# A change to a kernel

A Trainium2 kernel in raw Bass for eight cores. Each change is traced through the code before it is run; then its result is given, and at the end why.

## The inputs

From the reference program:

~~~python
D_MODEL = 1024
BATCH = 1
SEQ = 1024
DEPTH = 1
MIX_WIDTH = D_MODEL
ATTN_WIDTH = MIX_WIDTH // 2
POOL_WIDTH = MIX_WIDTH - ATTN_WIDTH
N_DIFF_HEADS = 4
DIFF_HEAD_DIM = ATTN_WIDTH // N_DIFF_HEADS // 2
DIFF_V_DIM = 2 * DIFF_HEAD_DIM
POOL_WINDOWS = (2, 4, 8, 16)
N_POOL_GROUPS = len(POOL_WINDOWS)
POOL_GROUP_DIM = POOL_WIDTH // N_POOL_GROUPS
IN_WIDTH = 3 * ATTN_WIDTH + POOL_WIDTH
FF_MULTIPLE = 256
D_FF = ((8 * D_MODEL + 3 * FF_MULTIPLE - 1) // (3 * FF_MULTIPLE)) * FF_MULTIPLE
Q_BLOCK = 128
NORM_EPS = 1e-5
kernel_name = "hymba_diffattn_multiscale_pool_block"
_drawn_inputs = setup_inputs
def setup_inputs(seed: int = 0) -> dict:
    key = jax.random.key(seed)
    ks = jax.random.split(key, 14)
    f32 = jnp.float32
    def nrm(k, shape, fan_in):
        return jax.random.normal(k, shape, f32) * (fan_in ** -0.5)
    def gain(k, shape):
        return 1.0 + 0.02 * jax.random.normal(k, shape, f32)
    return {
        "x": jax.random.normal(ks[0], (BATCH, SEQ, D_MODEL), f32),
        "norm1_g": gain(ks[1], (DEPTH, D_MODEL)),
        "w_in": nrm(ks[2], (DEPTH, D_MODEL, IN_WIDTH), D_MODEL),
        "lam_qk": 0.1 * jax.random.normal(ks[3], (DEPTH, 4, DIFF_HEAD_DIM), f32),
        "subln_g": gain(ks[4], (DEPTH, DIFF_V_DIM)),
        "pool_w": nrm(ks[5], (DEPTH, N_POOL_GROUPS, POOL_GROUP_DIM, POOL_GROUP_DIM), POOL_GROUP_DIM),
        "pool_scale": gain(ks[6], (DEPTH, POOL_WIDTH)),
        "w_out": nrm(ks[7], (DEPTH, MIX_WIDTH, D_MODEL), MIX_WIDTH),
        "norm2_g": gain(ks[8], (DEPTH, D_MODEL)),
        "w_gate": nrm(ks[9], (DEPTH, D_MODEL, D_FF), D_MODEL),
        "w_up": nrm(ks[10], (DEPTH, D_MODEL, D_FF), D_MODEL),
        "w_down": nrm(ks[11], (DEPTH, D_FF, D_MODEL), D_FF),
        "final_g": gain(ks[12], (D_MODEL,)),
    }
def setup_inputs(seed=0):
    import zlib
    import numpy as np
    out = dict(_drawn_inputs(seed))
    spreads = {}
    factors = {'lam_qk': 8.0, 'subln_g': 5.884, 'pool_scale': 5.288, 'norm2_g': 5.004, 'final_g': 2.894}
    for name, (base, spread) in spreads.items():
        noise = np.random.default_rng([zlib.crc32(name.encode()), seed]).standard_normal(out[name].shape)
        drawn = base * np.exp(spread * noise) if base else spread * noise
        out[name] = __import__('jax').numpy.asarray(drawn.astype(out[name].dtype))
    for name, factor in factors.items():
        out[name] = (out[name] * factor).astype(out[name].dtype)
    return out
~~~

## The kernel

This version passes the check below. Parts that the changes do not touch are left out, as marked.

~~~python
import math
from contextlib import ExitStack
import numpy as np
import concourse.bass as bass
from concourse import mybir
F32 = mybir.dt.float32
F32R = mybir.dt.float32r
ALU = mybir.AluOpType
ACT = mybir.ActivationFunctionType
CORES = 8
P = 128
BANK = 512
KIB = 1024
SEQ = D = 1024
HD = 64
H = G = 4
FF = 2816
NT = SEQ // P
KD = D // P
HALF = SEQ // 2
ATTN = H * P
POOL_WINDOWS = (2, 4, 8, 16)
NORM_EPS = 1e-5
LAMBDA_INIT = 0.8 - 0.6 * math.exp(-0.3 * 0)
SCALE = HD ** -0.5
# ... lines 26 to 28 left out
RUNS = 4
RUN = P // RUNS
STRETCH = SEQ // RUNS
HALO = max(POOL_WINDOWS)
SEEN = HALO + RUN
OWN = RUNS * SEEN
OTILE = OWN // 2
SPLIT = 6
FC = 256
NCH = FF // FC
FB = FC // P
GU_SLOTS, DN_SLOTS, DN_HIGH = 5, 4, 3
def hybrid_block(nc, x_all, x_cols, x_own, x_res, w_q, w_k01, w_k23, w_v, w_u, w_out, w_gu, w_dn, g1_col, g2, gf, lam,
                 subln_col, pool_w, pscale_col, q_pos, k_pos, inv_count, out):
    with ExitStack() as ctx:
        def sem(name):
            return ctx.enter_context(nc.semaphore(name))
        def at(name, offset, shape, dt=F32):
            return nc.alloc_sbuf_tensor_at(name, [P, *shape], dt, offset=offset)
        RA = 2 * KIB
        RB = RA + 64 * KIB
        RC = RB + 64 * KIB
        RD = RC + 32 * KIB
        RE = RD + 28 * KIB
        RF = RE + 16 * KIB
        xT_raw = at("xT_raw", RA, [KD, SEQ])
        xT_lo = at("xT_lo", RA, [KD, SEQ], F32R)
        xT_hi = at("xT_hi", RA + 32 * KIB, [KD, SEQ], F32R)
# ... lines 57 to 59 left out
        uT = [at(f"uT{b}", RA + 56 * KIB + b * 1536, [2, OWN]) for b in range(2)]
# ... lines 61 to 65 left out
        hTo = at("hTo", RB + 56 * KIB, [KD, OWN])
# ... lines 67 to 69 left out
        wk01_high = at("wk01_high", RC + 8 * KIB, [KD, 2 * P], F32R)
        wk23_raw = [at(f"wk{h}_raw", RC + 16 * KIB + (h - 2) * 8 * KIB, [KD, P]) for h in (2, 3)]
        wk23_low = [at(f"wk{h}_low", RC + 16 * KIB + (h - 2) * 8 * KIB, [KD, P], F32R) for h in (2, 3)]
        wk23_high = [at(f"wk{h}_high", RC + 20 * KIB + (h - 2) * 8 * KIB, [KD, P], F32R) for h in (2, 3)]
        prob = at("prob", RC, [2, 2, SEQ])
        zT = at("zT", RC + 16 * KIB, [KD, H * P])
        silu_g = at("silu_g", RC + 16 * KIB, [2, FC])
        gated = at("gated", RC + 18 * KIB, [2, FC])
        act_hi = at("act_hi", RC + 20 * KIB, [2, FC], F32R)
        act_lo = at("act_lo", RC + 22 * KIB, [2, FC], F32R)
        a_n = at("a_n", RC + 28 * KIB, [H, P])
        sq_junk = [at("sq_junk0", RD, [D]), at("sq_junk1", RD + 8 * KIB, [D])]
        kpos = at("kpos", RD + 4 * KIB, [SEQ])
        xo_junk_v = at("xo_junk_v", RD + 12 * KIB, [D])
        xo = at("xo", RD + 16 * KIB, [2, D])
        xo_junk = at("xo_junk", RD + 24 * KIB, [D])
        attT_hi = at("attT_hi", RD, [SPLIT, H, P], F32R)
# ... lines 87 to 96 stand in the diff
        h2n = at("h2n", RE, [D])
        h2T_hi = at("h2T_hi", RE + 4 * KIB, [KD, P], F32R)
        h2T_lo = at("h2T_lo", RE + 8 * KIB, [KD, P], F32R)
        y_out = at("y_out", RE + 12 * KIB, [D])
        mask = at("mask", RF, [SEQ])
# ... lines 102 to 109 stand in the diff
        ident = at("ident", RF + 14 * KIB, [P])
        small = [RF + 14 * KIB + 512]
        def tiny(name, n):
            offset, small[0] = small[0], small[0] + 32 * -(-n // 8)
            return at(name, offset, [n])
        g1c, pscale, sub_gain = tiny("g1c", KD), tiny("pscale", G), tiny("sub_gain", 2)
        qpos, mhalf = tiny("qpos", 2), tiny("mhalf", NT)
        lam_sum, lam_exp, neg_lam = tiny("lam_sum", 2), tiny("lam_exp", 2), tiny("neg_lam", 2)
        ss_o, ms_o, rs_o = tiny("ss_o", 2), tiny("ms_o", 2), tiny("rs_o", 2)
        ss_x, ms_x, rs_x = tiny("ss_x", NT), tiny("ms_x", NT), tiny("rs_x", NT)
        smax, nbias, lsum = tiny("smax", 2 * H), tiny("nbias", 2 * H), tiny("lsum", 2 * H)
        eps_l, rl2, l1_lam, cc = tiny("eps_l", H), tiny("rl2", H), tiny("l1_lam", H), tiny("cc", H)
        ss_a, ms_a, sc_a = tiny("ss_a", H), tiny("ms_a", H), tiny("sc_a", H)
        ss_2, ms_2, rs_2 = tiny("ss_2", 2), tiny("ms_2", 2), tiny("rs_2", 2)
        ss_3, ms_3, rs_3 = tiny("ss_3", 3), tiny("ms_3", 3), tiny("rs_3", 2)
        lam_at = -(-small[0] // KIB) * KIB
# ... lines 126 to 133 stand in the diff
        dn_raw = [at(f"dn_raw{i}", o, [FB, D]) for i, o in enumerate(dn_at)]
        dn_low = [at(f"dn_low{i}", o, [FB, D], F32R) for i, o in enumerate(dn_at)]
        gu_high = [at(f"gu_high{i}", o, [KD, 2 * FC], F32R) for i, o in enumerate(gu_hi_at)]
        dn_high = [at(f"dn_high{i}", o, [FB, D], F32R) for i, o in enumerate(dn_hi_at)]
# ... lines 138 to 146 stand in the diff
            return 2 * h + half + 1
        def rooted(t):
            return 1 if t < 4 else 2 if t < 6 else 3
        WO_PARTS = (slice(4, 6), slice(0, 2), slice(2, 4), slice(6, 8))
        LAST_PARTS = (slice(0, HALF), slice(HALF, HALF + 256), slice(HALF + 256, D))
        def out_cols(cols):
            return PS[:, cols.start // BANK, cols.start % BANK:(cols.stop - 1) % BANK + 1]
        def runs(ap):
            return ap.rearrange("p (r n) -> p r n", r=RUNS)
        def u_cols(g):
            return slice(HALO - POOL_WINDOWS[g], SEEN)
        xo_here = [sem(f"xo_here{i}") for i in range(2)]
# ... lines 159 to 165 stand in the diff
        wo_here = [sem(f"wo_here{i}") for i in range(4)]
        gu_here = [[sem(f"gu_here{s}_{i}") for i in range(2)] for s in range(GU_SLOTS)]
        dn_here = [sem(f"dn_here{s}") for s in range(DN_SLOTS)]
        ident_set, mhalf_set, poolc, dvec = sem("ident_set"), sem("mhalf_set"), sem("poolc"), sem("dvec")
        sq_o, sq_o_v, pow_o, xon_ready, xo_mm, hto_a, hto_v = (
# ... lines 171 to 180 stand in the diff
        t_mm, t_hi, t_lo = sem("t_mm"), sem("t_hi"), sem("t_lo")
        z_mm, z_even, z_odd, a_mm = sem("z_mm"), sem("z_even"), sem("z_odd"), sem("a_mm")
        sq_a, sq_a_v, ms_a_ready, pow_a, an_ready, at_mm, at_hi, at_lo = (
            sem("sq_a"), sem("sq_a_v"), sem("ms_a_ready"), sem("pow_a"), sem("an_ready"), sem("at_mm"), sem("at_hi"), sem("at_lo"))
        wo_hi, wo_lo, o_mm = sem("wo_hi"), sem("wo_lo"), sem("o_mm")
        x2_ready, sq_2, pow_2, h2_ready = sem("x2_ready"), sem("sq_2"), sem("pow_2"), sem("h2_ready")
        h2_mm, h2_hi, h2_lo = sem("h2_mm"), sem("h2_hi"), sem("h2_lo")
        gu_hi, gu_lo, dn_hi, dn_lo = sem("gu_hi"), sem("gu_lo"), sem("dn_hi"), sem("dn_lo")
        gu_mm, silu_done, gated_ready, ft_mm, act_hi_ready, act_lo_ready = (
            sem("gu_mm"), sem("silu_done"), sem("gated_ready"), sem("ft_mm"), sem("act_hi_ready"), sem("act_lo_ready"))
        d_mm, y_sum, y_gain, sq_3, pow_3, out_done = (
            sem("d_mm"), sem("y_sum"), sem("y_gain"), sem("sq_3"), sem("pow_3"), sem("out_done"))
        y_ready = [sem(f"y_ready{i}") for i in range(2)]
        def halves(i):
            return slice(i * HALF, (i + 1) * HALF)
        def block_cols(i):
            return slice(i * P, (i + 1) * P)
# ... lines 198 to 201 left out
        def _(sp):
            def load_xt(n):
                k, cols = xt_part(n)
                sp.dma_start(xT_raw[:, k, cols], x_cols[k, :, cols]).then_inc(xt_here[n], 16)
            def load_wk01(i):
                ks = slice(2 * i, 2 * i + 2)
                sp.dma_start(wk01_raw[:, ks, :], w_k01[:, ks, :]).then_inc(wk_here[i], 16)
            def load_wk23(h):
# ... lines 210 to 215 stand in the diff
            load_xt(1)
            load_xt(2)
# ... lines 218 to 247 stand in the diff
                    sp.wait_ge(gu_mm, c - GU_SLOTS + 1)
                for i in range(2):
                    ks = slice(4 * i, 4 * i + 4)
                    sp.dma_start(gu_raw[c % GU_SLOTS][:, ks, :], w_gu[c, :, ks, :]).then_inc(gu_here[c % GU_SLOTS][i], 16)
            def load_dn(c):
                if c >= DN_SLOTS:
                    sp.wait_ge(d_mm, c - DN_SLOTS + 1)
                sp.dma_start(dn_raw[c % DN_SLOTS][:, :, :], w_dn[c]).then_inc(dn_here[c % DN_SLOTS], 16)
            sp.wait_ge(s_read, 2 * H)
# ... lines 257 to 266 stand in the diff
            for c in range(2, NCH):
                if c + 1 < NCH:
                    load_gu(c + 1)
                load_dn(c)
                if c == 2:
                    sp.wait_ge(h2_ready, 2)
                    sp.dma_start(gf_row[:, :], gf.to_broadcast([P, D])).then_inc(gf_here, 16)
            for i in range(2):
                sp.wait_ge(y_ready[i], 1)
                sp.dma_start(out[:, halves(i)], y_out[:, halves(i)]).then_inc(out_done, 16)
            sp.wait_ge(out_done, 32)
        @block.gpsimd
        def _(gp):
# ... lines 280 to 292 left out
            rows = slice(0, OTILE)
# ... lines 294 to 311 left out
        def _(act):
# ... lines 313 to 317 left out
            def high_wk23(h):
                act.wait_ge(wk_here[2 + h], 16)
                nc.scalar.copy(wk23_high[h - 2][:, :, :], wk23_raw[h - 2][:, :, :]).then_inc(wk_hi, 1)
            def high_xt(n):
                k, cols = xt_part(n)
                act.wait_ge(xt_here[n], 16)
                nc.scalar.activation(xT_hi[:, k, cols], xT_raw[:, k, cols], ACT.Copy, scale=g1c[:, k:k + 1]).then_inc(xt_hi, 1)
            def square_x(t):
                act.wait_ge(x_here[t], 16)
                if t >= 2:
                    act.wait_ge(sq_x, t - 1)
                nc.scalar.activation(sq_junk[t % 2][:, :], xn[:, t, :], ACT.Square, accum_out=ss_x[:, t:t + 1]).then_inc(sq_x, 1)
            def high_h(t):
                act.wait_ge(pow_x, rooted(t))
# ... lines 332 to 341 stand in the diff
                    act.wait_ge(nb_ready, i + 1)
                    nc.scalar.activation(prob[:, h % 2, r, :], prob[:, h % 2, r, :], ACT.Exp, bias=nbias[:, i:i + 1],
                                         scale=SCALE, accum_out=lsum[:, i:i + 1]).then_inc(exp_done, 1)
            def high_t(h):
                if h == 0:
                    act.wait_ge(s_mm, 2)
                for b in range(2):
                    act.wait_ge(t_mm, 2 * h + b + 1)
                    blocks = bank(T_BANK + b).rearrange("p (n c) -> p n c", c=P)
                    n = min(SPLIT - 4 * b, 4)
# ... lines 352 to 363 stand in the diff
                for g in range(G):
                    nc.scalar.activation(mix_hi[:, H + g, :], bank(Y_BANK)[:, block_cols(g)], ACT.Copy,
                                         scale=pscale[:, g:g + 1]).then_inc(y_hi, 1)
            act.wait_ge(g1_here, 16)
            high_wk01(0)
            high_xt(0)
            high_xt(1)
            high_xt(2)
# ... lines 372 to 423 stand in the diff
                if i == 3:
                    act.wait_ge(y_mm, 1)
                nc.scalar.copy(wo_high[:, WO_PARTS[i], :], wo_raw[:, WO_PARTS[i], :]).then_inc(wo_hi, 1)
            def high_gu(c, i):
                ks = slice(4 * i, 4 * i + 4)
# ... lines 429 to 433 left out
                nc.scalar.copy(gu_high[c % 2][:, ks, :], gu_raw[c % GU_SLOTS][:, ks, :]).then_inc(gu_hi, 1)
# ... lines 435 to 452 left out
            for h in range(2):
                nc.scalar.activation(a_n[:, h, :], bank(A_BANK + h)[:, 0:P], ACT.Square,
                                     accum_out=ss_a[:, h:h + 1]).then_inc(sq_a, 1)
            high_gu(0, 1)
            act.wait_ge(at_mm, 1)
            nc.scalar.activation(mix_hi[:, 0:H, :], bank(AT_BANK).rearrange("p (h c) -> p h c", c=P), ACT.Copy,
                                 scale=sub_gain[:, 0:1]).then_inc(at_hi, 1)
# ... lines 460 to 496 left out
            for i, cols in enumerate(LAST_PARTS):
                act.wait_ge(y_sum, i + 1)
                nc.scalar.activation(h2n[:, cols], x2[:, cols], ACT.Square, scale=D ** -0.5,
                                     accum_out=ss_3[:, i:i + 1]).then_inc(sq_3, 1)
# ... lines 501 to 504 left out
        def _(ve):
# ... lines 506 to 515 left out
            def low_wk23(h):
                ve.wait_ge(wk_hi, 3 + h)
                nc.vector.tensor_tensor(wk23_low[h - 2][:, :, :], wk23_raw[h - 2][:, :, :],
                                        wk23_high[h - 2][:, :, :].bitcast(F32), ALU.subtract).then_inc(wk_lo, 1)
            def low_xt(n):
                k, cols = xt_part(n)
                ve.wait_ge(xt_hi, n + 1)
                nc.vector.scalar_tensor_tensor(out=xT_lo[:, k, cols], in0=xT_raw[:, k, cols], scalar=g1c[:, k:k + 1],
                                               in1=xT_hi[:, k, cols].bitcast(F32), op0=ALU.mult,
                                               op1=ALU.subtract).then_inc(xt_lo, 1)
            def low_h(t):
                ve.wait_ge(hn_hi, t + 1)
                nc.vector.scalar_tensor_tensor(out=xn_lo[:, t, :], in0=xn[:, t, :], scalar=rs_x[:, t:t + 1],
                                               in1=xn_hi[:, t, :].bitcast(F32), op0=ALU.mult,
                                               op1=ALU.subtract).then_inc(hn_lo, 1)
            def late_h(t):
# ... lines 532 to 545 stand in the diff
                first = HALO - w + 2
                ve.wait_ge(u_ready, g + 1)
                link(nc.vector.tensor_tensor(win[0][:, :, first:SEEN], u[:, :, first:SEEN], u[:, :, first - 1:SEEN - 1], ALU.add))
                a, reach = 0, 2
                while reach < w:
                    first += reach
                    link(nc.vector.tensor_tensor(win[1 - a][:, :, first:SEEN], win[a][:, :, first:SEEN],
# ... lines 553 to 556 left out
                nc.vector.tensor_tensor(runs(resid[:, g, :]), mean, u[:, :, HALO:SEEN], ALU.subtract).then_inc(res_ready, 1)
                ve.wait_ge(res_ready, g + 1)
            def mask_max(h):
                ve.wait_ge(s_mm, h + 1)
                if h >= 2:
                    ve.wait_ge(t_mm, 2 * (h - 1))
                for r in range(2):
                    i = 2 * h + r
                    nc.vector.tensor_tensor_reduce(
                        out=prob[:, h % 2, r, :],
                        in0=PS[:, S_BANK + 2 * r:S_BANK + 2 * r + 2, :].rearrange("p b n -> p (b n)"),
                        in1=mask[:, :], scale=1.0, scalar=LOWEST, op0=ALU.add, op1=ALU.max,
                        accum_out=smax[:, i:i + 1]).then_inc(s_read, 1)
                    ve.wait_ge(s_read, i + 1)
                    nc.vector.tensor_scalar(nbias[:, i:i + 1], smax[:, i:i + 1], -SCALE, None, ALU.mult).then_inc(nb_ready, 1)
            def combine(h):
                ve.wait_ge(exp_done, 2 * h + 1)
                link(nc.vector.tensor_scalar(l1_lam[:, h:h + 1], lsum[:, 2 * h:2 * h + 1], neg_lam[:, 0:1], None, ALU.mult))
                ve.wait_ge(exp_done, 2 * h + 2)
                link(nc.vector.reciprocal(rl2[:, h:h + 1], lsum[:, 2 * h + 1:2 * h + 2]))
                link(nc.vector.tensor_tensor(cc[:, h:h + 1], rl2[:, h:h + 1], l1_lam[:, h:h + 1], ALU.mult))
                for b in range(2):
                    nc.vector.scalar_tensor_tensor(out=prob[:, h % 2, 0, halves(b)], in0=prob[:, h % 2, 1, halves(b)],
                                                   scalar=cc[:, h:h + 1], in1=prob[:, h % 2, 0, halves(b)], op0=ALU.mult,
                                                   op1=ALU.add).then_inc(att_ready, 1)
            def low_t(h):
                for b in range(2):
                    n = min(SPLIT - 4 * b, 4)
                    ve.wait_ge(t_hi, 3 * h + (3 if b else 1))
                    blocks = bank(T_BANK + b).rearrange("p (n c) -> p n c", c=P)[:, 0:n, :]
                    nc.vector.tensor_tensor(attT_lo[:, 4 * b:4 * b + n, h, :], blocks,
                                            attT_hi[:, 4 * b:4 * b + n, h, :].bitcast(F32), ALU.subtract).then_inc(t_lo, 1)
            low_wk01(0)
            low_xt(0)
            low_xt(1)
            low_xt(2)
# ... lines 593 to 665 stand in the diff
            ve.wait_ge(inv_here, 16)
            pooling(0)
            pooling(1)
            def low_wo(i):
                ve.wait_ge(wo_hi, i + 1)
                nc.vector.tensor_tensor(wo_low[:, WO_PARTS[i], :], wo_raw[:, WO_PARTS[i], :],
                                        wo_high[:, WO_PARTS[i], :].bitcast(F32), ALU.subtract).then_inc(wo_lo, 1)
# ... lines 673 to 694 left out
            for h in range(2, H):
                nc.vector.tensor_tensor_reduce(out=h2n[:, block_cols(h)], in0=a_n[:, h, :], in1=a_n[:, h, :],
                                               scale=1.0, scalar=0.0, op0=ALU.mult, op1=ALU.add,
                                               accum_out=ss_a[:, h:h + 1]).then_inc(sq_a_v, 1)
# ... lines 699 to 773 left out
        def _(pe):
            def three(dst, a_hi, a_lo, b_hi, b_lo, start, stop):
                nc.tensor.matmul(dst, a_hi, b_hi, start=start, stop=False)
                nc.tensor.matmul(dst, a_hi, b_lo, start=False, stop=False)
                return nc.tensor.matmul(dst, a_lo, b_hi, start=False, stop=stop)
            def two_halves(banks, a_hi, a_lo, b_hi, b_lo, start, stop):
                for a, b, first, last in ((a_hi, b_hi, start, False), (a_hi, b_lo, False, False), (a_lo, b_hi, False, stop)):
                    mm = [nc.tensor.matmul(bank(banks + i), a, b[:, halves(i)], start=first, stop=last) for i in range(2)]
# ... lines 782 to 785 left out
            def transpose_own():
                pe.wait_ge(xon_ready, 2)
                for b in range(4):
                    for i in range(2):
                        for a in range(2):
                            c0 = i * OWN + a * OTILE
                            tr = nc.tensor.transpose(bank(XO_BANK + b)[:, c0:c0 + OTILE], xo[0:OTILE, a, block_cols(2 * b + i)],
                                                     ident[0:OTILE, 0:OTILE])
                    tr.then_inc(xo_mm, 1)
            def first_keys():
                four = [(h, half) for h in range(2) for half in range(2)]
                for half in range(2):
                    pe.wait_ge(wk_hi, 1)
                    pe.wait_ge(xt_hi, half + 1)
# ... lines 800 to 802 left out
                pe.wait_ge(wk_lo, 1)
                for h, half in four:
                    nc.tensor.matmul(bank(K_BANK[h, half]), wk01_low[:, 0, block_cols(h)], xT_hi[:, 0, halves(half)],
                                     start=False, stop=False)
                pe.wait_ge(xt_lo, 2)
                for h, half in four:
# ... lines 809 to 814 stand in the diff
                        mm = three(bank(K_BANK[h, half]), wk01_high[:, k, block_cols(h)], wk01_low[:, k, block_cols(h)],
# ... lines 816 to 863 stand in the diff
                    for i in range(4):
# ... lines 865 to 879 stand in the diff
                pe.wait_ge(pool_here, 32)
                for g in range(G):
                    mm = nc.tensor.matmul(bank(Y_BANK)[:, block_cols(g)], pw[:, g, :], resid[:, g, :], start=True, stop=True)
                mm.then_inc(y_mm, 1)
# ... lines 884 to 911 stand in the diff
            def att_h(d):
                dst = bank(d % 2).rearrange("p (h q) -> p h q", h=H)
                for kb in range(NT):
                    if d == 0:
                        if kb % 4 == 0:
                            pe.wait_ge(t_lo, 2 * (H - 1) + kb // 4 + 1)
                        if kb < SPLIT:
                            pe.wait_ge(hn_lo, kb + 1)
                        else:
                            pe.wait_ge(hn_late, kb - SPLIT + 1)
# ... lines 922 to 926 left out
                    else:
                        mm = nc.tensor.matmul(dst[:, :, q0:P], xn[:, kb, ds], attT_late[:, kb - SPLIT, :, q0:P],
                                              start=False, stop=kb == NT - 1)
                mm.then_inc(z_mm, 1)
            def values(d):
                z_copied(d)
                for h in range(H):
                    mm = nc.tensor.matmul(bank(A_BANK + h)[:, 0:P], zT[:, d, block_cols(h)], wv[:, d, block_cols(h)],
# ... lines 935 to 1053 left out
    rows = lay(x)[0]
# ... lines 1055 to 1101 left out
~~~

## The check

Each version is built for the chip and then run in the instruction-level simulator with its race detector on. The run must end, and the outputs must be finite and agree with the reference within bounds. A version can fail by a data race, a semaphore race, a deadlock, NaN or inf, wrong values, a read of memory that it has not written, or a refusal by the build. The simulator fills memory that was never written with NaN and refuses most reads of bytes that still belong to an earlier tile.

## Change 1, to the kernel above

~~~diff
--- before.py
+++ after.py
@@ -87,10 +87,8 @@
         attT_late = at("attT_late", RD + 12 * KIB, [NT - SPLIT, H, P])
         attT_lo = at("attT_lo", RD + 16 * KIB, [SPLIT, H, P], F32R)
         x2 = at("x2", RD + 24 * KIB, [D])
-        k_at = [RD, RD + 8 * KIB, RC + 16 * KIB, RC + 24 * KIB]
-        kT_f = [at(f"kT_f{h}", o, [SEQ]) for h, o in enumerate(k_at)]
-        kT_lo = [at(f"kT_lo{h}", o, [SEQ], F32R) for h, o in enumerate(k_at)]
-        kT_hi = [at(f"kT_hi{h}", o + 4 * KIB, [SEQ], F32R) for h, o in enumerate(k_at)]
+        k_at = [RD, RD + 4 * KIB, RC + 16 * KIB, RC + 20 * KIB]
+        kT = [at(f"kT{h}", o, [SEQ]) for h, o in enumerate(k_at)]
         wq = at("wq", RE, [H, KD, P])
         wu = [at(f"wu{g}", RE + g * 4 * KIB, [KD, P]) for g in range(G)]
         wv = at("wv", RE, [KD, ATTN])
@@ -102,8 +100,7 @@
         g2_row = at("g2_row", RF, [D])
         gf_row = at("gf_row", RF, [D])
         rs_row = at("rs_row", RF + 4 * KIB, [SEQ])
-        qT_hi = at("qT_hi", RF + 8 * KIB, [H, P], F32R)
-        qT_lo = at("qT_lo", RF + 10 * KIB, [H, P], F32R)
+        qT = at("qT", RF + 8 * KIB, [H, P])
         mix_hi = at("mix_hi", RF + 4 * KIB, [KD, P], F32R)
         mix_lo = at("mix_lo", RF + 8 * KIB, [KD, P], F32R)
         inv_cnt = at("inv_cnt", RF + 12 * KIB, [G, P])
@@ -126,8 +123,8 @@
         lam_in = at("lam_in", lam_at, [4, HD])
         lam_pr = at("lam_pr", lam_at + KIB, [2, HD])
         gu_at = [RC, RB, RB + 16 * KIB, RA, RA + 16 * KIB]
-        dn_at = [RD, RD + 8 * KIB, RA + 32 * KIB, RA + 40 * KIB]
-        gu_hi_at = [RB + 32 * KIB, RB + 48 * KIB]
+        dn_at = [RB + 56 * KIB, RB + 48 * KIB, RA + 32 * KIB, RA + 40 * KIB]
+        gu_hi_at = [RB + 32 * KIB, RD]
         dn_hi_at = [RD + 16 * KIB, RA + 48 * KIB, RA + 56 * KIB]
         gu_raw = [at(f"gu_raw{i}", o, [KD, 2 * FC]) for i, o in enumerate(gu_at)]
         gu_low = [at(f"gu_low{i}", o, [KD, 2 * FC], F32R) for i, o in enumerate(gu_at)]
@@ -138,9 +135,9 @@
         PS = ctx.enter_context(nc.psum_tensor("PS", [P, 8, BANK], F32))
         def bank(b):
             return PS[:, b, :]
-        K_BANK = {(0, 0): 0, (0, 1): 1, (1, 0): 2, (1, 1): 3, (2, 0): 7, (2, 1): 4, (3, 0): 7, (3, 1): 4}
-        XO_BANK, Q_BANK, RS_BANK, S_BANK, T_BANK = 4, 4, 5, 0, 5
-        U_BANK = (7, 4)
+        K_BANK = {(0, 0): 0, (0, 1): 1, (1, 0): 2, (1, 1): 3, (2, 0): 4, (2, 1): 5, (3, 0): 4, (3, 1): 5}
+        XO_BANK, Q_BANK, S_BANK, T_BANK = 4, 6, 0, 6
+        RS_BANK, U_BANK = (7, 5), (4, 5)
         Y_BANK, AT_BANK, A_BANK, H2_BANK, GU_BANK, FT_BANK = 7, 6, 2, 6, 2, 4
         WARM_BANK = 7
         def k_done(h, half):
@@ -159,7 +156,7 @@
         x_here = [sem(f"x_here{t}") for t in range(NT)]
         xt_here = [sem(f"xt_here{n}") for n in range(KD + 1)]
         g1_here, consts_here, pool_here, inv_here = sem("g1_here"), sem("consts_here"), sem("pool_here"), sem("inv_here")
-        wq_here = [sem(f"wq_here{i}") for i in range(2)]
+        wq_here = [sem(f"wq_here{h}") for h in range(H)]
         wu_here = [sem(f"wu_here{g}") for g in range(G)]
         wk_here = [sem(f"wk_here{i}") for i in range(6)]
         wv_here, x2_here, g2_here, gf_here = sem("wv_here"), sem("x2_here"), sem("g2_here"), sem("gf_here")
@@ -171,10 +168,9 @@
             sem("sq_o"), sem("sq_o_v"), sem("pow_o"), sem("xon_ready"), sem("xo_mm"), sem("hto_a"), sem("hto_v"))
         sq_x, pow_x, rs_mm, rs_row_ready = sem("sq_x"), sem("pow_x"), sem("rs_mm"), sem("rs_row_ready")
         xt_hi, xt_lo, hn_hi, hn_lo, hn_late = sem("xt_hi"), sem("xt_lo"), sem("hn_hi"), sem("hn_lo"), sem("hn_late")
-        q_mm, qt_hi, qt_lo, u_mm, u_ready = sem("q_mm"), sem("qt_hi"), sem("qt_lo"), sem("u_mm"), sem("u_ready")
+        q_mm, qt_ready, u_mm, u_ready = sem("q_mm"), sem("qt_ready"), sem("u_mm"), sem("u_ready")
         lam_ready, lam_a, mask_ready = sem("lam_ready"), sem("lam_a"), sem("mask_ready")
-        wk_hi, wk_lo, k_mm, kt_f, kt_hi, kt_lo = (
-            sem("wk_hi"), sem("wk_lo"), sem("k_mm"), sem("kt_f"), sem("kt_hi"), sem("kt_lo"))
+        wk_hi, wk_lo, k_mm, kt_ready = sem("wk_hi"), sem("wk_lo"), sem("k_mm"), sem("kt_ready")
         s_mm, s_read, nb_ready, exp_done, att_ready = (
             sem("s_mm"), sem("s_read"), sem("nb_ready"), sem("exp_done"), sem("att_ready"))
         res_ready, y_mm, y_hi, y_lo = sem("res_ready"), sem("y_mm"), sem("y_hi"), sem("y_lo")
@@ -210,6 +206,8 @@
                 sp.dma_start(wk23_raw[h - 2][:, :, :], w_k23[h - 2]).then_inc(wk_here[2 + h], 16)
             def load_x(t):
                 sp.dma_start(xn[:, t, :], x_all[t * P:(t + 1) * P, :]).then_inc(x_here[t], 16)
+            def load_wq(h):
+                sp.dma_start(wq[:, h, :, :], w_q[:, h, :, :]).then_inc(wq_here[h], 16)
             sp.dma_start(g1c[:, :], g1_col).then_inc(g1_here, 16)
             load_wk01(0)
             load_xt(0)
@@ -218,30 +216,31 @@
             for i in range(1, 4):
                 load_wk01(i)
                 load_xt(2 * i + 1)
-                if i == 3:
-                    for j in range(2):
-                        sp.dma_start(xo[0:OTILE, j, :], x_own[j * OTILE:(j + 1) * OTILE, :]).then_inc(xo_here[j], 16)
                 load_xt(2 * i + 2)
-            for i in range(2):
-                sp.dma_start(wq[:, 2 * i:2 * i + 2, :, :], w_q[:, 2 * i:2 * i + 2, :, :]).then_inc(wq_here[i], 16)
+            for j in range(2):
+                sp.dma_start(xo[0:OTILE, j, :], x_own[j * OTILE:(j + 1) * OTILE, :]).then_inc(xo_here[j], 16)
             load_wk23(2)
             for t in range(NT):
                 load_x(t)
-            load_wk23(3)
+            load_wq(0)
+            sp.dma_start(kpos[:, :], k_pos.to_broadcast([P, SEQ])).then_inc(consts_here, 16)
+            sp.dma_start(qpos[:, 0:1], q_pos).then_inc(consts_here, 16)
             sp.dma_start(lam_in[:, :, :], lam.to_broadcast([P, 4, HD])).then_inc(consts_here, 16)
             sp.dma_start(sub_gain[:, 1:2], subln_col).then_inc(consts_here, 16)
-            sp.dma_start(qpos[:, 0:1], q_pos).then_inc(consts_here, 16)
-            sp.dma_start(kpos[:, :], k_pos.to_broadcast([P, SEQ])).then_inc(consts_here, 16)
+            load_wq(1)
+            load_wk23(3)
+            load_wq(2)
+            load_wq(3)
             sp.dma_start(inv_cnt[:, :, :], inv_count.to_broadcast([P, G, P])).then_inc(inv_here, 16)
             sp.dma_start(pscale[:, :], pscale_col).then_inc(pool_here, 16)
             sp.dma_start(pw[:, :, :], pool_w).then_inc(pool_here, 16)
-            sp.wait_ge(q_mm, 1)
             for g in range(G):
+                sp.wait_ge(q_mm, g + 1)
                 sp.dma_start(wu[g][:, :, :], w_u[:, g, :, :]).then_inc(wu_here[g], 16)
             sp.wait_ge(k_mm, 2 * H)
             for i in range(4):
                 sp.dma_start(wo_raw[:, WO_PARTS[i], :], w_out[:, WO_PARTS[i], :]).then_inc(wo_here[i], 16)
-            sp.wait_ge(u_mm, 2)
+            sp.wait_ge(u_mm, G)
             sp.dma_start(wv[:, :, :], w_v).then_inc(wv_here, 16)
             def load_gu(c):
                 if c >= GU_SLOTS:
@@ -257,10 +256,11 @@
             sp.dma_start(g2_row[:, :], g2.to_broadcast([P, D])).then_inc(g2_here, 16)
             sp.wait_ge(t_mm, 2 * H)
             load_gu(0)
+            sp.wait_ge(y_mm, 1)
+            load_dn(0)
             sp.wait_ge(z_mm, KD)
             sp.dma_start(x2[:, :], x_res).then_inc(x2_here, 16)
             load_gu(1)
-            load_dn(0)
             load_gu(2)
             load_dn(1)
             sp.wait_ge(o_mm, 2)
@@ -332,10 +332,10 @@
                 nc.scalar.activation(xn_hi[:, t, :], xn[:, t, :], ACT.Copy, scale=rs_x[:, t:t + 1]).then_inc(hn_hi, 1)
             def copy_rs(i):
                 act.wait_ge(rs_mm, i + 1)
-                nc.scalar.copy(rs_row[:, halves(i)], bank(RS_BANK + i)).then_inc(rs_row_ready, 1)
-            def high_kt(h, half):
-                act.wait_ge(kt_f, k_done(h, half))
-                nc.scalar.copy(kT_hi[h][:, halves(half)], kT_f[h][:, halves(half)]).then_inc(kt_hi, 1)
+                nc.scalar.copy(rs_row[:, halves(i)], bank(RS_BANK[i])).then_inc(rs_row_ready, 1)
+            def copy_q(h):
+                act.wait_ge(q_mm, h + 1)
+                nc.scalar.copy(qT[:, h, :], bank(Q_BANK)[:, block_cols(h)]).then_inc(qt_ready, 1)
             def exps(h):
                 for r in range(2):
                     i = 2 * h + r
@@ -352,12 +352,12 @@
                     nc.scalar.copy(attT_hi[:, 4 * b:4 * b + n, h, :], blocks[:, 0:n, :]).then_inc(t_hi, 1)
                     if n < 4:
                         nc.scalar.copy(attT_late[:, :, h, :], blocks[:, n:4, :]).then_inc(t_hi, 1)
-            def copy_u(b):
-                act.wait_ge(u_mm, b + 1)
-                for i in range(2):
-                    seen = u_cols(2 * b + i)
-                    nc.scalar.copy(runs(uT[b][:, i, :])[:, :, seen],
-                                   runs(bank(U_BANK[b])[:, i * OWN:(i + 1) * OWN])[:, :, seen]).then_inc(u_ready, 1)
+            def copy_u(g):
+                act.wait_ge(u_mm, g + 1)
+                b, i = divmod(g, 2)
+                seen = u_cols(g)
+                nc.scalar.copy(runs(uT[b][:, i, :])[:, :, seen],
+                               runs(bank(U_BANK[b])[:, i * OWN:(i + 1) * OWN])[:, :, seen]).then_inc(u_ready, 1)
             def high_y():
                 act.wait_ge(y_mm, 1)
                 act.wait_ge(pool_here, 32)
@@ -372,52 +372,47 @@
             for i in range(1, 4):
                 high_wk01(i)
                 high_xt(2 * i + 1)
-                if i == 3:
-                    act.wait_ge(xo_here[0], 16)
-                    nc.scalar.activation(xo_junk[0:OTILE, :], xo[0:OTILE, 0, :], ACT.Square,
-                                         accum_out=ss_o[0:OTILE, 0:1]).then_inc(sq_o, 1)
                 high_xt(2 * i + 2)
+            act.wait_ge(xo_here[0], 16)
+            nc.scalar.activation(xo_junk[0:OTILE, :], xo[0:OTILE, 0, :], ACT.Square,
+                                 accum_out=ss_o[0:OTILE, 0:1]).then_inc(sq_o, 1)
+            high_wk23(2)
+            for t in range(4):
+                square_x(t)
             for b in range(2):
                 act.wait_ge(xo_mm, b + 1)
                 for i in range(2):
                     k = 2 * b + i
                     nc.scalar.activation(hTo[:, k, :], bank(XO_BANK + b)[:, i * OWN:(i + 1) * OWN], ACT.Copy,
                                          scale=g1c[:, k:k + 1]).then_inc(hto_a, 1)
-            high_wk23(2)
-            for t in range(6):
+            for t in range(4, NT):
                 square_x(t)
-            act.wait_ge(q_mm, 1)
-            nc.scalar.copy(qT_hi[:, :, :], bank(Q_BANK).rearrange("p (h c) -> p h c", c=P)).then_inc(qt_hi, 1)
-            square_x(6)
             high_h(0)
-            square_x(7)
-            high_h(1)
             copy_rs(0)
             copy_rs(1)
-            high_kt(0, 0)
-            high_kt(0, 1)
-            high_wk23(3)
-            high_kt(1, 0)
-            high_kt(1, 1)
+            copy_q(0)
+            high_h(1)
             act.wait_ge(lam_ready, 1)
             nc.scalar.activation(lam_exp[:, :], lam_sum[:, :], ACT.Exp).then_inc(lam_a, 1)
+            copy_q(1)
+            exps(0)
+            high_wk23(3)
             high_h(2)
-            exps(0)
-            high_kt(2, 0)
-            high_kt(2, 1)
+            exps(1)
+            copy_q(2)
+            copy_q(3)
             high_h(3)
             high_t(0)
-            exps(1)
             high_h(4)
-            high_kt(3, 0)
-            high_kt(3, 1)
             exps(2)
+            high_h(5)
             high_t(1)
-            high_h(5)
             copy_u(0)
             exps(3)
+            copy_u(1)
+            copy_u(2)
             high_t(2)
-            copy_u(1)
+            copy_u(3)
             high_t(3)
             def high_wo(i):
                 act.wait_ge(wo_here[i], 16)
@@ -532,14 +527,10 @@
                 ve.wait_ge(pow_x, rooted(t))
                 nc.vector.tensor_scalar(xn[:, t, :], xn[:, t, :], rs_x[:, t:t + 1], None, ALU.mult).then_inc(hn_late, 1)
             def scaled_kt(h, half):
-                ve.wait_ge(k_mm, k_done(h, half if h < 2 else 1))
+                ve.wait_ge(k_mm, k_done(h, half))
                 ve.wait_ge(rs_row_ready, half + 1)
-                nc.vector.tensor_tensor(kT_f[h][:, halves(half)], bank(K_BANK[h, half]), rs_row[:, halves(half)],
-                                        ALU.mult).then_inc(kt_f, 1)
-            def low_kt(h, half):
-                ve.wait_ge(kt_hi, k_done(h, half))
-                nc.vector.tensor_tensor(kT_lo[h][:, halves(half)], kT_f[h][:, halves(half)],
-                                        kT_hi[h][:, halves(half)].bitcast(F32), ALU.subtract).then_inc(kt_lo, 1)
+                nc.vector.tensor_tensor(kT[h][:, halves(half)], bank(K_BANK[h, half]), rs_row[:, halves(half)],
+                                        ALU.mult).then_inc(kt_ready, 1)
             def pooling(g):
                 w = POOL_WINDOWS[g]
                 u = runs(uT[g // 2][:, g % 2, :])
@@ -593,73 +584,60 @@
             for i in range(1, 4):
                 low_wk01(i)
                 low_xt(2 * i + 1)
-                if i == 3:
-                    ve.wait_ge(xo_here[1], 16)
-                    nc.vector.tensor_tensor_reduce(out=xo_junk_v[0:OTILE, :], in0=xo[0:OTILE, 1, :], in1=xo[0:OTILE, 1, :],
-                                                   scale=1.0, scalar=0.0, op0=ALU.mult, op1=ALU.add,
-                                                   accum_out=ss_o[0:OTILE, 1:2]).then_inc(sq_o_v, 1)
                 low_xt(2 * i + 2)
+            ve.wait_ge(xo_here[1], 16)
+            nc.vector.tensor_tensor_reduce(out=xo_junk_v[0:OTILE, :], in0=xo[0:OTILE, 1, :], in1=xo[0:OTILE, 1, :],
+                                           scale=1.0, scalar=0.0, op0=ALU.mult, op1=ALU.add,
+                                           accum_out=ss_o[0:OTILE, 1:2]).then_inc(sq_o_v, 1)
             ve.wait_ge(pow_o, 1)
             for i in range(2):
                 nc.vector.tensor_scalar(xo[0:OTILE, i, :], xo[0:OTILE, i, :], rs_o[0:OTILE, i:i + 1], None,
                                         ALU.mult).then_inc(xon_ready, 1)
+            low_wk23(2)
             for b in range(2, 4):
                 ve.wait_ge(xo_mm, b + 1)
                 for i in range(2):
                     k = 2 * b + i
                     nc.vector.tensor_scalar(hTo[:, k, :], bank(XO_BANK + b)[:, i * OWN:(i + 1) * OWN], g1c[:, k:k + 1], None,
                                             ALU.mult).then_inc(hto_v, 1)
-            low_wk23(2)
-            ve.wait_ge(qt_hi, 1)
-            nc.vector.tensor_tensor(qT_lo[:, :, :], bank(Q_BANK).rearrange("p (h c) -> p h c", c=P),
-                                    qT_hi[:, :, :].bitcast(F32), ALU.subtract).then_inc(qt_lo, 1)
+            for t in range(SPLIT, NT):
+                late_h(t)
+            low_h(0)
+            for h in range(2):
+                for half in range(2):
+                    scaled_kt(h, half)
             ve.wait_ge(consts_here, 16 * 4)
             nc.vector.tensor_scalar(mask[:, :], kpos[:, :], qpos[:, 0:1], MASKED, ALU.is_gt, ALU.mult).then_inc(mask_ready, 1)
-            low_h(0)
-            low_h(1)
-            for t in range(SPLIT, NT):
-                late_h(t)
-            ve.wait_ge(mask_ready, 1)
-            scaled_kt(0, 0)
-            scaled_kt(0, 1)
-            low_kt(0, 0)
-            scaled_kt(1, 0)
-            low_kt(0, 1)
-            scaled_kt(1, 1)
-            low_wk23(3)
-            low_kt(1, 0)
-            low_kt(1, 1)
-            scaled_kt(2, 0)
-            scaled_kt(2, 1)
             for r in range(2):
                 link(nc.vector.tensor_tensor(lam_pr[:, r, :], lam_in[:, 2 * r, :], lam_in[:, 2 * r + 1, :], ALU.mult))
                 link(nc.vector.reduce_sum(lam_sum[:, r:r + 1], lam_pr[:, r, :], mybir.AxisListType.X))
             nc.vector.tensor_scalar(sub_gain[:, 0:1], sub_gain[:, 1:2], 1.0 - LAMBDA_INIT, None, ALU.mult).then_inc(lam_ready, 1)
             ve.wait_ge(lam_ready, 1)
+            ve.wait_ge(mask_ready, 1)
             mask_max(0)
             ve.wait_ge(lam_a, 1)
             link(nc.vector.tensor_scalar(neg_lam[:, 1:2], lam_exp[:, 1:2], -LAMBDA_INIT, None, ALU.add))
             link(nc.vector.tensor_tensor(neg_lam[:, 0:1], neg_lam[:, 1:2], lam_exp[:, 0:1], ALU.subtract))
+            low_h(1)
+            combine(0)
+            low_wk23(3)
+            scaled_kt(2, 0)
+            scaled_kt(2, 1)
+            mask_max(1)
             low_h(2)
-            low_kt(2, 0)
-            combine(0)
-            low_kt(2, 1)
-            mask_max(1)
+            combine(1)
+            low_t(0)
             low_h(3)
-            low_t(0)
-            combine(1)
             scaled_kt(3, 0)
+            mask_max(2)
+            low_h(4)
+            combine(2)
             scaled_kt(3, 1)
-            mask_max(2)
-            low_kt(3, 0)
-            low_kt(3, 1)
-            low_h(4)
             low_t(1)
-            combine(2)
+            mask_max(3)
             low_h(5)
-            mask_max(3)
+            combine(3)
             low_t(2)
-            combine(3)
             low_t(3)
             l1 = lsum[:, :].rearrange("p (h r) -> p h r", r=2)[:, :, 0]
             nc.vector.scalar_tensor_tensor(out=eps_l[:, :], in0=l1, scalar=NORM_EPS, in1=l1, op0=ALU.mult, op1=ALU.mult)
@@ -809,6 +787,8 @@
                     nc.tensor.matmul(bank(K_BANK[h, half]), wk01_high[:, 0, block_cols(h)], xT_lo[:, 0, halves(half)],
                                      start=False, stop=False)
                 for k in range(1, KD):
+                    if k == KD - 1:
+                        transpose_own()
                     pe.wait_ge(wk_lo, k // 2 + 1)
                     pe.wait_ge(xt_lo, k + 2)
                     for h, half in four:
@@ -816,48 +796,41 @@
                                    xT_hi[:, k, halves(half)], xT_lo[:, k, halves(half)], False, k == KD - 1)
                         if k == KD - 1:
                             mm.then_inc(k_mm, 1)
-                    if k == 5:
-                        transpose_own()
-            def keys(h, half):
-                dst = bank(K_BANK[h, half])
+            def keys(h, half, first=0, last=KD):
                 pe.wait_ge(wk_lo, 3 + h)
+                for k in range(first, last):
+                    mm = three(bank(K_BANK[h, half]), wk23_high[h - 2][:, k, :], wk23_low[h - 2][:, k, :],
+                               xT_hi[:, k, halves(half)], xT_lo[:, k, halves(half)], k == 0, k == KD - 1)
+                if last == KD:
+                    mm.then_inc(k_mm, 1)
+            def queries(h):
+                pe.wait_ge(wq_here[h], 16)
                 for k in range(KD):
-                    mm = three(dst, wk23_high[h - 2][:, k, :], wk23_low[h - 2][:, k, :], xT_hi[:, k, halves(half)],
-                               xT_lo[:, k, halves(half)], k == 0, k == KD - 1)
-                mm.then_inc(k_mm, 1)
-            def queries():
-                pe.wait_ge(hto_a, 4)
-                pe.wait_ge(hto_v, 4)
-                for h in range(H):
-                    pe.wait_ge(wq_here[h // 2], 16)
-                    for k in range(KD):
-                        mm = nc.tensor.matmul(bank(Q_BANK)[:, block_cols(h)], wq[:, h, k, :], runs(hTo[:, k, :])[:, :, HALO:SEEN],
-                                              start=k == 0, stop=k == KD - 1)
+                    mm = nc.tensor.matmul(bank(Q_BANK)[:, block_cols(h)], wq[:, h, k, :], runs(hTo[:, k, :])[:, :, HALO:SEEN],
+                                          start=k == 0, stop=k == KD - 1)
                 mm.then_inc(q_mm, 1)
             def spread_roots(i):
                 pe.wait_ge(pow_x, rooted(4 * i + 3))
                 for j in range(4):
                     t = 4 * i + j
-                    tr = nc.tensor.transpose(bank(RS_BANK + i)[:, block_cols(j)], rs_x[:, t:t + 1].to_broadcast([P, P]), ident[:, :])
+                    tr = nc.tensor.transpose(bank(RS_BANK[i])[:, block_cols(j)], rs_x[:, t:t + 1].to_broadcast([P, P]), ident[:, :])
                 tr.then_inc(rs_mm, 1)
             def scores(h):
-                pe.wait_ge(kt_f, 4)
-                pe.wait_ge(qt_lo, 1)
+                pe.wait_ge(qt_ready, h + 1)
                 if h > 0:
                     pe.wait_ge(s_read, 2 * h)
                 for half in range(2):
-                    pe.wait_ge(kt_lo, 2 * h + half + 1)
-                    for a, b, first, last in ((qT_hi, kT_hi[h], True, False), (qT_hi, kT_lo[h], False, False),
-                                              (qT_lo, kT_hi[h], False, True)):
-                        for r in range(2):
-                            rows = slice(r * HD, (r + 1) * HD)
-                            mm = nc.tensor.matmul(bank(S_BANK + 2 * r + half), a[rows, h, :], b[rows, halves(half)],
-                                                  start=first, stop=last)
+                    pe.wait_ge(kt_ready, k_done(max(h, 1), 1))
+                    for r in range(2):
+                        rows = slice(r * HD, (r + 1) * HD)
+                        mm = nc.tensor.matmul(bank(S_BANK + 2 * r + half), qT[rows, h, :], kT[h][rows, halves(half)],
+                                              start=True, stop=True)
                 mm.then_inc(s_mm, 1)
             def transpose_att(h):
                 for b in range(2):
                     pe.wait_ge(att_ready, 2 * h + b + 1)
                     if h == 0:
+                        pe.wait_ge(qt_ready, H)
                         pe.wait_ge(rs_row_ready, 2)
                     else:
                         pe.wait_ge(t_lo, 2 * (h - 1) + b + 1)
@@ -865,15 +838,14 @@
                         tr = nc.tensor.transpose(bank(T_BANK + b)[:, block_cols(i)], prob[:, h % 2, 0, block_cols(4 * b + i)],
                                                  ident[:, :])
                     tr.then_inc(t_mm, 1)
-            def pool_in(b):
-                for i in range(2):
-                    g = 2 * b + i
-                    seen = u_cols(g)
-                    pe.wait_ge(wu_here[g], 16)
-                    dst = runs(bank(U_BANK[b])[:, i * OWN:(i + 1) * OWN])[:, :, seen]
-                    for k in range(KD):
-                        mm = nc.tensor.matmul(dst, wu[g][:, k, :], runs(hTo[:, k, :])[:, :, seen],
-                                              start=k == 0, stop=k == KD - 1)
+            def pool_in(g):
+                b, i = divmod(g, 2)
+                seen = u_cols(g)
+                pe.wait_ge(wu_here[g], 16)
+                dst = runs(bank(U_BANK[b])[:, i * OWN:(i + 1) * OWN])[:, :, seen]
+                for k in range(KD):
+                    mm = nc.tensor.matmul(dst, wu[g][:, k, :], runs(hTo[:, k, :])[:, :, seen],
+                                          start=k == 0, stop=k == KD - 1)
                 mm.then_inc(u_mm, 1)
             def pool_out():
                 pe.wait_ge(res_ready, G)
@@ -884,28 +856,35 @@
             pe.wait_ge(ident_set, 1)
             keep_warm(16)
             first_keys()
-            queries()
+            pe.wait_ge(hto_a, 2)
+            keys(2, 0)
             pe.wait_ge(hto_v, 4)
-            keys(2, 0)
             spread_roots(0)
+            pe.wait_ge(hto_a, 4)
             spread_roots(1)
-            pe.wait_ge(qt_lo, 1)
-            keys(2, 1)
+            queries(0)
+            pe.wait_ge(rs_row_ready, 2)
+            keys(2, 1, 0, 2)
             scores(0)
-            pe.wait_ge(kt_f, k_done(2, 0))
-            keys(3, 0)
+            queries(1)
+            keys(2, 1, 2)
             scores(1)
+            queries(2)
+            queries(3)
+            pe.wait_ge(kt_ready, k_done(2, 0))
+            keys(3, 0, 0, 2)
             transpose_att(0)
-            pe.wait_ge(kt_f, k_done(2, 1))
+            keys(3, 0, 2)
+            scores(2)
             keys(3, 1)
-            scores(2)
             transpose_att(1)
-            pe.wait_ge(kt_f, k_done(3, 0))
+            pe.wait_ge(kt_ready, k_done(3, 0))
             pool_in(0)
             scores(3)
+            pool_in(1)
+            pool_in(2)
             transpose_att(2)
-            pe.wait_ge(kt_f, k_done(3, 1))
-            pool_in(1)
+            pool_in(3)
             transpose_att(3)
             def z_copied(d):
                 pe.wait_ge(z_odd if d % 2 else z_even, d // 2 + 1)
~~~

### Trace

1. The diff in order:
 - Key tiles: `kT_f/kT_lo/kT_hi` become one fp32 `kT[h]` at RD, RD+4K, RC+16K, RC+20K.
 - `qT_hi/qT_lo` become `qT` at RF+8K.
 - `dn_at` and `gu_hi_at` move.
 - PSUM map: keys 2 and 3 use banks 4 and 5, Q and T use 6 (T also 7), RS uses (7, 5), U uses (4, 5).
 - Semaphores: four `wq_here`; `qt_ready` and `kt_ready` replace the split ones.
 - SP: loads reordered, with `wu` waits per group, `wv` after `u_mm` 4, `load_dn(0)` after `y_mm`.
 - ACT: per-head `copy_q`, per-group `copy_u`, new order.
 - DVE: `scaled_kt` writes `kT`, `low_kt` is gone, and the mask is moved after four `scaled_kt` calls.
 - PE: `transpose_own` moves to k=7, and queries, keys and `pool_in` are split up.

2. First the PE start, for a stall. `first_keys` at k=7 calls `transpose_own`, which waits `xon_ready` 2. DVE gives that after `low_xt(8)` and `pow_o`, neither of which needs `k_mm`. ACT supplies `sq_o` after `high_xt(8)`. No cycle is visible here; the gpsimd body is left out.

3. Banks 4 to 7 next. `keys(2, 0)` writes bank 4 after `pe.wait_ge(hto_a, 2)`, which are the two ACT reads of XO bank 4. `spread_roots(0)` writes bank 7 after `hto_v` 4. `spread_roots(1)` writes bank 5 after `hto_a` 4. `queries(0)` writes bank 6 with both counts already met, and these also cover its reads of `hTo`. `keys(2, 1, 0, 2)` takes bank 5 after `rs_row_ready` 2. These hand-overs are closed by the named waits.

4. Key tiles by bytes. `kT[0]` is RD..RD+4K and `kT[1]` is RD+4K..RD+8K. The first overlaps `sq_junk0`. `scaled_kt` waits `rs_row_ready`, which follows `spread_roots`, which waits `pow_x` up to `rooted(7)`=3. The roots depend on the square sums, so the junk writes should be over; the `pow_x` producer is left out.
 `kT[2]` and `kT[3]` lie in RC+16K..RC+24K, the bytes of `wk2`. `scaled_kt(2, 0)` waits only `k_done(2, 0)`=5 while `keys(2, 1)` still needs `wk23_low[0]`. However, on DVE it stands after `combine(0)` and before `mask_max(1)`, and `scaled_kt(2, 0)` is a risk to check.

5. Is that risk closed? Head 2 half 0 writes RC+16K..RC+18K, part of `wk23_low[0]` (RC+16K..RC+20K). `combine(0)` waits `exp_done` 2, which needs `scores(0)`; PE then still has `queries(1)` and `keys(2, 1, 2)` to issue. `keys(2, 1, 2)` reads `wk23_low[h - 2][:, k, :]` for k=2..7, at 512 B per k: RC+17K..RC+20K. DVE also has `low_wk23(3)` first, waiting `wk_hi` 6 from ACT, after `copy_q(1)`, hence after `queries(1)` but not after `keys(2, 1, 2)`. The old line had `half if h < 2 else 1`, which forced `k_done(h, 1)`=6; the new line `ve.wait_ge(k_mm, k_done(h, half))` asks for 5, met already by `keys(2, 0)`. No printed wait orders this write after those reads. That is a write-after-read hazard, on a weight tile still in use.

6. `kT[1]` against `kpos`. `kpos = at("kpos", RD + 4 * KIB, [SEQ])` is unchanged: RD+4K..RD+8K, exactly the bytes of `kT[1]`. SP loads it with `kpos[:, :], k_pos.to_broadcast` incrementing `consts_here`. Before, the old `kT_hi0` also lay there, yet `ve.wait_ge(mask_ready, 1)` preceded every `scaled_kt`. What now orders the use of these bytes?

7. DVE now runs `scaled_kt(0,0)`, `(0,1)`, `(1,0)`, `(1,1)` and only then `ve.wait_ge(consts_here, 16 * 4)` and the mask. `scaled_kt(1, half)` waits `k_mm` 3 or 4 and `rs_row_ready` 1 or 2. Those chains run through `xt`, `wk01`, `x_here` and `pow_x`; none contains `consts_here`. `load_wq(0)` is issued before `kpos`, and its completion says nothing about `kpos`: per the Trainium skill's DMA page, a DMA's full semaphore count shows that its data has landed. So the `kpos` DMA write and the DVE write of `kT[1]` are unordered.

8. What if the DMA happens to be early? Then `kT[1]` overwrites `kpos`, and `nc.vector.tensor_scalar(mask[:, :], kpos[:, :], ...)` compares scaled keys with `qpos`, giving a wrong causal mask. If late, `kT[1]` is lost. The mask's read also follows DVE's own write of the same bytes with no `kt_ready` wait, and the Trainium skill's Vector page says that a same-engine read-after-write needs one. Both outcomes damage values, and the access pair is unordered on every schedule.

9. Q bank, heads one by one. `queries(1)` follows `scores(0)`, which waits `qt_ready` 1, so `copy_q(0)` is done. `queries(2)` follows `scores(1)`, which waits `qt_ready` 2. Then `queries(3)` follows `queries(2)` directly, waiting only `wq_here[3]`, while `q_mm` 3 releases `copy_q(2)`, which reads bank 6. PE writes and ACT reads of one bank are unordered; the columns differ, but the Trainium skill's PSUM page counts that as a collision.

10. U banks. `pool_in(1)` writes bank 4 with only `wu_here[1]` and the intervening `scores(3)` in front (`s_read` 6, `qt_ready` 4, `kt_ready` 8); `copy_u(0)` reads bank 4 once `u_mm` is 1. `s_read` 6 and `kt_ready` 8 come from DVE; neither waits for `copy_u(0)`. The same holds for `pool_in(3)` and `copy_u(2)` on bank 5, where `transpose_att(2)` waits `att_ready` 6, from `exps(2)`, which ACT issues before `copy_u(0)`.

11. Remaining items. The fp32 operands `qT[rows, h, :]` and `kT[h][rows, ...]` start at partitions 0 or 64 on both sides, and the kernel already runs fp32 matmuls. `dn_raw0` at RB+56K covers `hTo`, and `load_dn(0)` follows `y_mm` 1, after all `pool_in`. The consumers of `gu_hi_at[1]`=RD are in left-out lines.

12. Weighing. No deadlock or illegal operand shows. Steps 6 to 8 are certain on every schedule: a DMA write, a DVE write and a DVE read on the same bytes with no ordering. Steps 5, 9 and 10 are further unordered pairs met later. Wrong mask values would follow, but the race detector should meet the `kpos`/`kT[1]` overlap first. The expected failure is a data race.

Verdict before the run: it fails with a data race (chance of passing: 3 in 100).

### Result

The version failed with a data race.

~~~text
RaceCondition: Single-core race (core 0)
WRITE(kT1_92) without proper synchronization with prior op WRITE(kpos_83) that updates consts_here to 16, but this WRITE only waited on consts_here >= 0. The prior op is SDMA packets on HWDGE queue of SP (qSPDynamicHW) engines 0,1,2,3,4,5,6,7,8,9,10,11,12,13,14,15 (#26 on engine 0).
Prior Instruction I-198 :  SP DMACopy out=[dt.float32@kpos_83_set:[[1024, 128], [1, 1024]]] in=[dt.float32@k_pos_set:[[0, 128], [1, 1024]]] queue=qSPDynamicHW mode=Copy oob_is_err=True cce_op=AluOpType.bypass single_packet=False ant_dge_precooked=True  update:S[consts_here]+=16
Current Instruction I-727 : DVE TensorTensor wait:S[rs_row_ready]>=1 out=[dt.float32@kT1_92_set:[[1024, 128], [1, 512]]] in=[dt.float32@PS_set+1024:[[4096, 128], [1, 512]], dt.float32@rs_row_108_set:[[1024, 128], [1, 512]]] op=AluOpType.mult  update:S[kt_ready]++1
~~~

## Trying a fix

Step 7 found this: the prior write is the `kpos` DMA (I-198, `consts_here`), the current one `kT1` in `scaled_kt(1, 0)` (I-727, `rs_row_ready` 1). The mask needs to precede head 1. The patch also closes steps 5, 9 and 10.

~~~diff
--- before.py
+++ after.py
@@ -528,5 +528,5 @@
                 nc.vector.tensor_scalar(xn[:, t, :], xn[:, t, :], rs_x[:, t:t + 1], None, ALU.mult).then_inc(hn_late, 1)
             def scaled_kt(h, half):
-                ve.wait_ge(k_mm, k_done(h, half))
+                ve.wait_ge(k_mm, k_done(h, 1 if h == 2 else half))
                 ve.wait_ge(rs_row_ready, half + 1)
                 nc.vector.tensor_tensor(kT[h][:, halves(half)], bank(K_BANK[h, half]), rs_row[:, halves(half)],
@@ -605,8 +605,10 @@
             low_h(0)
             for h in range(2):
+                if h == 1:
+                    ve.wait_ge(consts_here, 16 * 4)
+                    nc.vector.tensor_scalar(mask[:, :], kpos[:, :], qpos[:, 0:1], MASKED, ALU.is_gt, ALU.mult).then_inc(mask_ready, 1)
+                    ve.wait_ge(mask_ready, 1)
                 for half in range(2):
                     scaled_kt(h, half)
-            ve.wait_ge(consts_here, 16 * 4)
-            nc.vector.tensor_scalar(mask[:, :], kpos[:, :], qpos[:, 0:1], MASKED, ALU.is_gt, ALU.mult).then_inc(mask_ready, 1)
             for r in range(2):
                 link(nc.vector.tensor_tensor(lam_pr[:, r, :], lam_in[:, 2 * r, :], lam_in[:, 2 * r + 1, :], ALU.mult))
@@ -806,4 +808,6 @@
             def queries(h):
                 pe.wait_ge(wq_here[h], 16)
+                if h > 0:
+                    pe.wait_ge(qt_ready, h)
                 for k in range(KD):
                     mm = nc.tensor.matmul(bank(Q_BANK)[:, block_cols(h)], wq[:, h, k, :], runs(hTo[:, k, :])[:, :, HALO:SEEN],
@@ -843,4 +847,6 @@
                 seen = u_cols(g)
                 pe.wait_ge(wu_here[g], 16)
+                if i == 1:
+                    pe.wait_ge(u_ready, g)
                 dst = runs(bank(U_BANK[b])[:, i * OWN:(i + 1) * OWN])[:, :, seen]
                 for k in range(KD):
~~~

`consts_here` 64 puts the DMA before the mask, and `mask_ready` puts the mask's read before `kT[1]`. The added waits are met by earlier work: `k_mm` 6 by `keys(2, 1, 2)`, `qt_ready` 3 by `copy_q(2)`, `u_ready` 1 and 3 by `copy_u(0)` and `copy_u(2)`, so no cycle shows. The remaining risk is a second overlap among the moved tiles, whose neighbours partly stand in left-out lines. Chance of passing: 77 in 100.

The patched version passed the check.

The run confirms that the patched order passes; the patched version was not run on a chip. The `consts_here` and `mask_ready` waits cure the fault, but `scaled_kt(1, half)` now follows the mask and all four constant loads. Only `queries(3)` gains order from the `qt_ready` waits. The `k_mm`, `qt_ready` and `u_ready` hunks were not tested alone. Moving `kpos` to bytes free at its load would also mend the overlap.

## Why change 1 failed

The deciding rule is the one that step 7 names: a DMA's full count shows that its data has landed, and DVE wrote `kT[1]` with none of `consts_here` waited for. In the passing kernel `kT_hi0` lay over `kpos`, but `ve.wait_ge(mask_ready, 1)` stood before every `scaled_kt`, and `kT_hi0` followed through `kt_f`. A chip is exposed too (not run): an early load gives a mask computed from keys, a late one overwrites keys.

The trace in hindsight. The forecast was right, and steps 6 and 7 decided it. Step 12 overstates one point: the mask's read of `kpos` stands behind `ve.wait_ge(consts_here, 16 * 4)`, so the DMA write and that read are ordered. The DMA write and the DVE write have no order, which is the pair in the message. The DVE write and the mask's read follow each other in program order with no `kt_ready` wait between them, as step 8 says. Step 4's chain gives only `pow_x` 1 for half 0; the later junk squares are covered because ACT issues them before `copy_rs(0)`. The producer of `pow_x`, used in steps 4 and 7, is in left-out lines.

The further faults in steps 5, 9 and 10 are likely real; no run showed them, since the failing run stopped at the first pair. The patched version has none of them: `scaled_kt(2, 0)` waits `k_mm` 6, `queries(3)` waits `qt_ready` 3, and `pool_in` waits `u_ready` 1 and 3 for groups 1 and 3. Step 10 leaves out the `t_lo` wait of `transpose_att(2)`, which does not order the pair either.

To carry over. When a change repacks tiles and moves a wait later on one engine, list every older tile at each new offset, and check that a DMA into those bytes is waited for at its full count before the first new write. Where several DMAs in flight together share a semaphore, as on `consts_here`, that is the count of all of them. Check also that the older tile's last read is ordered before that write.
